# A change to a kernel

A Trainium2 kernel in raw Bass. Each change is traced through the code before it is run; then its result is given, and at the end why.

## The inputs

From the reference program:

~~~python
D_MODEL = 1024
BATCH = 1
SEQ = 512
DEPTH = 1
N_META = 16
CONV_WIDTH = 3
D_CONV = D_MODEL
CONV_GROUPS = 16
SB_HEAD_DIM = 64
SB_HEADS = 16
D_ATTN = SB_HEADS * SB_HEAD_DIM
N_BRANCH = 2
D_IN = 3 * D_CONV + 3 * D_ATTN + N_BRANCH * D_MODEL
D_FF = 2816
Q_BLOCK = 128
RMS_EPS = 1e-6
CHUNK = 64
SSM_WIDTH = 1024
SSM_GROUP = 16
SSM_GROUPS = SSM_WIDTH // SSM_GROUP
SSM_STATE = 64
DT_MIN = 1e-3
DT_MAX = 1e-1
MLA_HEADS = 16
QK_NOPE = 64
QK_ROPE = 32
V_HEAD = 64
Q_LORA = 256
KV_LORA = 256
MLA_WIDTH = MLA_HEADS * V_HEAD
ROPE_BASE = 10000.0
EPS = 1e-6
IN_SPLITS = (SSM_WIDTH, SSM_WIDTH, Q_LORA, KV_LORA, QK_ROPE, MLA_WIDTH, D_MODEL, D_MODEL)
IN_WIDTH = sum(IN_SPLITS)
_drawn_inputs = setup_inputs
def setup_inputs(seed=0):
    out = dict(first_inputs(seed))
    for name, value in second_inputs(seed + 1).items():
        if name != "x":
            out[name + "_2"] = value
    return out
def setup_inputs(seed=0):
    import zlib
    import numpy as np
    out = dict(_drawn_inputs(seed))
    spreads = {}
    factors = {'b_gate': 8.0,
     'b_ada_2': 6.686,
     'g_pre_2': 8.0,
     'ssm_log_dt_2': 34.12,
     'ssm_a_re_2': 64.0,
     'ssm_a_im_2': 24.296,
     'ssm_b_re_2': 36.664,
     'ssm_b_im_2': 37.4,
     'ssm_c_re_2': 35.4,
     'ssm_c_im_2': 37.784,
     'b_glu_2': 62.835,
     'g_q_norm_2': 8.0,
     'g_kv_norm_2': 8.0,
     'g_post_2': 50.31}
    for name, (base, spread) in spreads.items():
        noise = np.random.default_rng([zlib.crc32(name.encode()), seed]).standard_normal(out[name].shape)
        drawn = base * np.exp(spread * noise) if base else spread * noise
        out[name] = __import__('jax').numpy.asarray(drawn.astype(out[name].dtype))
    for name, factor in factors.items():
        out[name] = (out[name] * factor).astype(out[name].dtype)
    return out
~~~

## The kernel

This version passes the check below. Parts that the changes do not touch are left out, as marked.

~~~python
from contextlib import ExitStack
import concourse.bass as bass
from concourse import mybir
import numpy as np
F32 = mybir.dt.float32
F32R = mybir.dt.float32r
I32 = mybir.dt.int32
ALU = mybir.AluOpType
ACT = mybir.ActivationFunctionType
AX = mybir.AxisListType
P = 128
D = 1024
DT = D // P
META = 16
SEQ = 512
# ... lines 16 to 22 left out
FT = FF // P
# ... lines 24 to 59 left out
SCORE = 1440
# ... lines 61 to 67 left out
SUB = 8
NC = SEQ // SUB
PAIRS = GROUPS // 2
PT_ = PAIRS // DT
GT = GROUPS // DT
LATT = 256 // P
# ... lines 74 to 135 left out
def build(nc, weights, cond, params, tokens, bmat, cmat, positions, out):
    ctx = ExitStack()
    with ctx:
        def sem(name):
            return ctx.enter_context(nc.semaphore(name))
# ... lines 141 to 147 left out
        U = [40960 + UNIT * k for k in range(9)]
# ... lines 149 to 174 left out
        M1 = M0 + 4 * SCORE + 5120
        CT = sb("CT", [P, L1], M1)
        VT = sb("VT", [P, L1], M1 + 2112)
        CV = sb("CV", [P, L1], M1 + 4224)
        PP = sb("PP", [P, L1 + 2], M1 + 6336)
        RB = sb("RB", [P, 2, L1], M1 + 8480)
        SQ = sb("SQ", [P, 2, L1], M1 + 12704)
        KS = [KS0, sb("KS1", [P, KPAD], M1 + 12704, F32R)]
        M2 = M1 + 16928
        IDENT = sb("IDENT", [P, P], M2)
        ONES = sb("ONES", [P, P], M2 + 512)
        STAGE = sb("STAGE", [P, 2, P], M2 + 1024)
        NTRI = sb("NTRI", [P, P], M2 + 2048, F32R)
        NONE = sb("NONE", [P, P], M2 + 2560, F32R)
        CR = sb("CR", [P, 16], M2 + 3072)
        CHL = sb("CHL", [P, DT, 2], M2 + 3136, F32R)
        MST = sb("MST", [48, P], M2 + 1024)
        NP = params.shape[1]
        RSTD = sb("RSTD", [P, 8], M2 + 3200)
        PRM = sb("PRM", [P, NP], M2 + 3360)
        M3 = -(-(M2 + 3360 + NP * 4) // 32) * 32
        MB = sb("MB", [P, 24], M3)
        GG = sb("GG", [P, 16], M3 + 96)
        LATER = sb("LATER", [P, 432], M1 + 8480)
        GH = sb("GH", [P, 432], M1 + 8480 + 1728, F32R)
# ... lines 200 to 208 left out
        US = sb("US", [P, GROUPS, NC], V[2])
# ... lines 210 to 222 left out
        assert V[8] + 24576 + 4096 <= M2
        GST = sb("GST", [P, S2], M3 + 160)
        SA1 = sb("SA1", [P, L1], M1 + 4224)
# ... lines 226 to 231 left out
        def places(start, end):
            at = [start]
            def place(name, shape, dt=F32):
                size = 4 * int(np.prod(shape[1:]))
                t = sb(name, shape, at[0], dt)
                at[0] += -(-size // 32) * 32
                assert at[0] <= end, name
                return t
            return place, at
        place, at5 = places(V[5], V[6])
        UT = place("UT", [P, 2, SUB, NC])
# ... lines 243 to 248 left out
        assert tables_at + 4 * PAIRS * (4 * 8 + SUB + 1) == M1
        place, _ = places(tables_at, M1)
        WAR_ = place("WAR_", [P, PAIRS, 8])
        WAI = place("WAI", [P, PAIRS, 8])
        WBR = place("WBR", [P, PAIRS, 8])
        WBI = place("WBI", [P, PAIRS, 8])
        PWI = place("PWI", [P, PAIRS, SUB + 1])
        place, _ = places(M3 + 160 + 2048, 212800)
        PWR = place("PWR", [P, PAIRS, SUB + 1])
        MAG, COS, SIN, FR, FI = (place(f"PAR{i}", [P, PAIRS]) for i in range(5))
        place, _ = places(U[4], U[5])
        DTT, LRDT, THETA, TURNS, SINH, ABR, ABI, DEN, PT1, PT2, NUM = (place(f"SM{i}", [P, PAIRS]) for i in range(11))
        TS = place("TS", [P, 2, 4 * PAIRS])
        BM = place("BM", [P, 2, PAIRS, GP])
        C1 = place("C1", [P, PAIRS, GP])
        C2 = place("C2", [P, PAIRS, GP])
        BQ = [place(f"BQ{x}", [P, PAIRS, GP]) for x in range(2)]
        place, _ = places(U[5], U[3] + FT * SEQ * 4)
        RVR = place("RVR", [P, PAIRS, SUB])
        RVI = place("RVI", [P, PAIRS, SUB])
        BQR = [place(f"BQR{k}", [P, PT_, GP, SUB]) for k in range(2)]
        BQI = [place(f"BQI{k}", [P, PT_, GP, SUB]) for k in range(2)]
        BQ_ALIVE = (U[4] - U[3]) // (SEQ * 4)
        assert BQ_ALIVE == 8
        place, _ = places(M1 + 8480, M1 + 8480 + 4 * L1)
        TURN = [place(f"TURN{i}", [P, PAIRS]) for i in range(4)]
# ... lines 275 to 280 stand in the diff
        K1 = place("K1", [P, PT_, SUB + 1, GP])
        K2 = place("K2", [P, PT_, SUB + 1, GP])
        CQR = place("CQR", [P, PT_, SUB + 1, GP])
        CQI = place("CQI", [P, PT_, SUB + 1, GP])
        place, at6 = places(V[6], tables_at)
        BBR = place("BBR", [P, PAIRS, GP])
        BBI = place("BBI", [P, PAIRS, GP])
        YT = place("YT", [P, SUB, PT_, GP])
        DD = place("DD", [P, GROUPS, GP])
        CPR = [place(f"CPR{k}", [P, PT_, SUB + 1, GP]) for k in range(3)]
        CPI = [place(f"CPI{k}", [P, PT_, SUB + 1, GP]) for k in range(3)]
        GS = place("GS", [GP, GT * P])
# ... lines 293 to 300 stand in the diff
        V2 = place("V2", [P, PT_, NC])
        MT = place("MT", [P, PT_, NC])
        SR = [place(f"SR{k}", [P, PT_, NC + 1]) for k in range(2)]
        SI = [place(f"SI{k}", [P, PT_, NC + 1]) for k in range(2)]
        place, at8 = places(V[2], V[3])
        LQH = place("LQH", [P, LATT * S2], F32R)
        LQL = place("LQL", [P, LATT * S2], F32R)
        LKH = place("LKH", [P, LATT * S2], F32R)
        LKL = place("LKL", [P, LATT * S2], F32R)
        place, at9 = places(V[5], V[6])
        Q2H = [place(f"Q2H{x}", [P, S2], F32R) for x in range(2)]
        Q2L = [place(f"Q2L{x}", [P, S2], F32R) for x in range(2)]
        K2H = [place(f"K2H{x}", [P, S2], F32R) for x in range(2)]
        K2L = [place(f"K2L{x}", [P, S2], F32R) for x in range(2)]
        LATF = sb("LATF", [P, 2 * LATT * S2], V[6])
        place, at10 = places(V[8], M2)
        TAB = place("TAB", [P, S2])
        RO = place("RO", [P, S2])
        POSI = sb("POSI", [P, S2], V[8] + 2048, I32)
        PTH = place("PTH", [P, 4, S2], F32R)
        PTL = place("PTL", [P, 4, S2], F32R)
        V2H = place("V2H", [P, 4 * P], F32R)
        V2L = place("V2L", [P, 4 * P], F32R)
        PB = place("PB", [P, 2, S2])
        VZ = place("VZ", [P, S2])
        MX = place("MX", [P, 8])
        NM = place("NM", [P, 8])
        SU = place("SU", [P, 8])
        RC = place("RC", [P, 8])
        R2 = sb("R2", [P, S2], M2 + 1024)
        mod_dram = nc.dram_tensor("mod_dram", (2, 24 * P), F32).ap()
        u_dram = nc.dram_tensor("u_dram", (D, SUB, NC), F32).ap()
# ... lines 333 to 338 stand in the diff
        Z = nc.alloc_psum_tensor("Z", [P, 1536], F32)
        ZT = nc.alloc_psum_tensor("ZT", [P, 512], F32)
        PTB = [Z[:, 1024:1536], ZT[:]]
        YP = Z[:, 1024:1536]
        JV = [halves(j[:])[:, :, 0:HALF] for j in J]
        JK = [halves(j[:])[:, :, 0:HALFK] for j in J]
        ZC = Z[:, 1024:1032]
        def token_blocks(width):
            n = 4 if width <= SEQ else 6
            return n, width // n
        def spread_out(e, width):
            if width > SEQ:
                return halves(Z[:, 0:1024])[:, :, 0:width // 2]
            return Z[:, 512 * (e % 2):512 * (e % 2) + width]
        g_pre, g_mix, g_pref, g_ffn, b_gate, cw_mix, cw_ffn = (PARAM[k] for k in (
            "g_pre_mix", "g_post_mix", "g_pre_ffn", "g_post_ffn", "b_gate", "conv_w_mix", "conv_w_ffn"))
        (a_bada, a_gpre2, a_gpost2, a_glat, a_bglu, a_are, a_aim, a_ldt, a_d, a_inv, a_sgn) = (PARAM[k] for k in (
            "b_ada", "g_pre_2", "g_post_2", "g_lat", "b_glu", "a_re", "a_im", "log_dt", "ssm_d", "inv_freq", "sign"))
        in_landed = sem("in_landed")
        x_landed = sem("x_landed")
        h_landed = sem("h_landed")
        w_landed = [sem(f"w_landed{s}") for s in range(RAW)]
        w_hi = sem("w_hi")
        w_lo = sem("w_lo")
        job_done = sem("job_done")
# ... lines 364 to 369 left out
        sq_done = sem("sq_done")
# ... lines 371 to 373 left out
        r_spread = sem("r_spread")
        xf_ready = sem("xf_ready")
        xh_ready = sem("xh_ready")
        xl_ready = sem("xl_ready")
# ... lines 378 to 405 left out
        m_lo = sem("m_lo")
        u_copied = sem("u_copied")
        fconv_step = sem("fconv_step")
        gelu_done = sem("gelu_done")
        f_hi = sem("f_hi")
        f_lo = sem("f_lo")
        down_done = sem("down_done")
        stored = sem("stored")
        zeroed_pool = sem("zeroed_pool")
        res_saved = sem("res_saved")
        mat_landed = sem("mat_landed")
        mod_rows = sem("mod_rows")
        mod_turned = sem("mod_turned")
        mod_saved = sem("mod_saved")
        mod_landed = sem("mod_landed")
        setup = sem("setup")
        trig_in = sem("trig_in")
        trig_out = sem("trig_out")
        ut_copied = sem("ut_copied")
        u_stored = [sem(f"u_stored{k}") for k in range(2)]
        us_landed = [sem(f"us_landed{k}") for k in range(2)]
        pool_step = sem("pool_step")
        cm_landed = sem("cm_landed")
        nci_ready = sem("nci_ready")
        cq_ready = sem("cq_ready")
# ... lines 431 to 436 stand in the diff
        bp_landed = [sem(f"bp_landed{k}") for k in range(2)]
        dd_ready = sem("dd_ready")
        pow_ready = sem("pow_ready")
        bt_turned = sem("bt_turned")
        g_done = sem("g_done")
        tk_landed = sem("tk_landed")
        b_done = sem("b_done")
        s_ready = sem("s_ready")
        y_done = sem("y_done")
        tk_zeroed = sem("tk_zeroed")
        tables_ready = sem("tables_ready")
        ygelu = sem("ygelu")
        yt_turned = sem("yt_turned")
        y_half = sem("y_half")
        yg_ready = sem("yg_ready")
        pos_landed = sem("pos_landed")
        pattern = sem("pattern")
        up_done = sem("up_done")
        q_top = sem("q_top")
        rope_ready = sem("rope_ready")
        rope_hi = sem("rope_hi")
        q_ready = sem("q_ready")
        kr_ready = sem("kr_ready")
        k_hi = sem("k_hi")
        kr_hi = sem("kr_hi")
# ... lines 462 to 496 left out
        def _(sp):
# ... lines 498 to 520 left out
            def mix(m):
                for k, row in enumerate((2, 3, 6, 7, 4, 5, 8, 9)):
# ... lines 523 to 531 left out
                s = n % RAW
                sp.wait_ge(w_lo, val(n - RAW + 1))
                sp.dma_start(WR[:, s, :], weights[n]).then_inc(w_landed[s], 16)
            for m in range(DT):
                load_one(N_OUT + 2 + 2 * m)
                load_one(N_OUT + 3 + 2 * m)
                if m == 0:
                    sp.wait_ge(job_done, N_OUT)
                sp.dma_start(H[:, m * L1:(m + 1) * L1], x_view[:, m]).then_inc(h_landed, 16)
                if m == 0:
                    sp.dma_start(BM[:], bmat).then_inc(mat_landed, 16)
                if m == 5:
                    store_mod(2 * D, 4 * P, DT + 1)
            load_weights(N_UP + 2)
            store_mod(2 * D + 4 * P, 4 * P, DT + 2)
            stream(N_UP + 4, N_UP + 8)
            sp.wait_ge(mod_saved, 16 * (DT + 2))
            sp.dma_start(MST[:], mod_dram.rearrange("r (x p) -> (r x) p", p=P)).then_inc(mod_landed, 16)
            stream(N_UP + 8, N_U)
            for m in range(3):
                load_one(N_U + m)
            sp.wait_ge(h_ready, 2 * DT)
            sp.dma_start(res_dram, H[:].rearrange("p (m t) -> p m t", m=DT)[:, :, META:]).then_inc(res_saved, 16)
            def load_cp(m):
                for x, dst in enumerate((CPR[m % 3], CPI[m % 3])):
                    sp.dma_start(dst[:].rearrange("p a i q -> p (a i q)"), cp_dram[m, x]).then_inc(cp_landed[m % 3], 16)
# ... lines 558 to 563 stand in the diff
            def load_us(half):
                for k in range(2):
                    sp.wait_ge(u_stored[k], val(16 * (2 * half + 2)))
                g = slice(half * GROUPS // 2, (half + 1) * GROUPS // 2)
                src = u_dram.rearrange("(g p) j c -> (p j) g c", p=GP)
                sp.dma_start(US[:, g], src[:, g]).then_inc(us_landed[half], 16)
            for m in range(3, DT):
                load_one(N_U + m)
                if m >= 4:
                    store_u(m - 4)
                if m == 4:
                    sp.wait_ge(bb_stored, 32)
                    for x, dst in enumerate((BBR, BBI)):
                        sp.dma_start(dst[:].rearrange("p a q -> p (a q)"), bb_dram[x]).then_inc(bb_landed, 16)
                if m in (5, 6):
                    sp.wait_ge(bq_stored[0], 16 * DT)
                    sp.wait_ge(bq_stored[1], 16 * DT)
                    sp.wait_ge(cq_stored[0], 16 * DT)
                    sp.wait_ge(cq_stored[1], 16 * DT)
                    load_bp(m - 5)
# ... lines 584 to 589 stand in the diff
                load_one(N_SSM + k)
                if k == 0:
                    load_us(0)
                store_u(4 + k)
            def load_kernel(m):
                t = t_turned(m) + 1
                sp.wait_ge(read_out[slot(t)], nth(t) + 1)
                if positive(m - 1):
                    sp.wait_ge(y_done, val(m - 1))
                sp.wait_ge(tk_zeroed, m % 2 + 1)
                src = GS[:].rearrange("p (g n) -> p g n", g=GT)
                for j in range(SUB):
                    sp.dma_start(TK[m % 2][j::SUB, :, j * GP:], src[:, :, 0:P - j * GP]).then_inc(tk_landed, 16)
            load_kernel(0)
            load_us(1)
            for m in range(DT):
                if N_SSM + 4 + m < N_ATT:
                    load_one(N_SSM + 4 + m)
                if m + 2 < DT:
                    sp.wait_ge(bt_turned, m + 1)
                    load_bp(m + 2)
                if m >= 1 and m + 2 < DT:
                    sp.wait_ge(y_done, m)
# ... lines 613 to 618 stand in the diff
            def store_gate(m):
                m = as_lin(m)
                sp.wait_ge(raw_gate, val(2 * m + 1))
                sp.dma_start(gate_dram[cols(m, 1)].rearrange("a p n -> (a p) n"), GST[:]).then_inc(gate_stored, 16)
            def attend(m):
                load_row(N_ATT + 4 * m, ROW_ATT + 2 * m)
                load_row(N_ATT + 4 * m + 1, ROW_ATT + 2 * m + 1)
                if positive(m):
                    store_gate(m - 1)
                load_row(N_ATT + 4 * m + 2, ROW_MERGE + 4 * m)
                load_row(N_ATT + 4 * m + 3, ROW_MERGE + 4 * m + 1)
            repeat(sp, DT, 1, attend)
            def load_gate(m, x):
                sp.dma_start(GSB[x][:], gate_dram[cols(m, 1)].rearrange("a p n -> (a p) n"))\
                  .then_inc(gate_landed[x], 16)
            def glu(m):
                load_row(N_GLU + 2 * m, ROW_GLU + 2 * m)
                load_row(N_GLU + 2 * m + 1, ROW_GLU + 2 * m + 1)
            glu(0)
            store_gate(DT - 1)
            repeat(sp, DT - 1, 1, lambda i: glu(i + 1))
            sp.wait_ge(gate_stored, 16 * DT)
            sp.wait_ge(job_done, N_GLU)
            for x in range(2):
                load_gate(x, x)
# ... lines 644 to 662 left out
        def _(pe):
            def job(n, t, xh, xl, ready=None, before=0, start=0, half=HALF):
# ... lines 665 to 669 left out
                for k in range(8):
                    w = slice(k * P, (k + 1) * P)
                    if ready is not None:
                        pe.wait_ge(ready, before + k + 1)
                    for i, (ws, xs) in enumerate(((WH, xh), (WH, xl), (WL, xh))):
                        for h in range(2):
                            a = k * L1 + start + h * half
                            mm = pe.matmul(o[:, 512 * h:512 * h + half], ws[:, s, w], xs[:, a:a + half],
                                           start=(k == 0 and i == 0), stop=(k == 7 and i == 2))
                mm.then_inc(job_done, 1)
            def real(n, t):
# ... lines 681 to 683 left out
                for k in range(8):
                    w = slice(k * P, (k + 1) * P)
                    for i, (ws, xs) in enumerate(((WH, XH), (WH, XL), (WL, XH))):
                        mm = pe.matmul(J[t % 2][:, 0:SEQ], ws[:, n % SPLIT, w], xs[:, k * L1 + META:(k + 1) * L1],
                                       start=(k == 0 and i == 0), stop=(k == 7 and i == 2))
                mm.then_inc(job_done, 1)
            def ada(n, width, first, last, before):
# ... lines 691 to 697 left out
                for k in range(tiles):
                    for i, ws in enumerate((WH, WL)):
                        mm = pe.matmul(ZT[0:2, 0:width], CHL[:, k0 + k], ws[:, s, k * width:(k + 1) * width],
# ... lines 701 to 722 left out
            def spread(e, width):
# ... lines 724 to 726 left out
                for b in range(n):
                    if width > SEQ:
                        half, at = b // 3, b % 3 * w
                        dst, first = o[:, half, at:at + w], at == 0
                    else:
                        dst, first = o[:, b * w:(b + 1) * w], b == 0
                    mm = pe.matmul(dst, RSTD[0:w, b:b + 1].to_broadcast([w, P]), IDENT[0:w, 0:w],
                                   start=first, stop=True, skip_group_check=True)
                mm.then_inc(r_spread, 1)
# ... lines 736 to 739 left out
            def scores(h):
                h = as_lin(h)
                r = slice(64 * (h % 2), 64 * (h % 2) + 64)
# ... lines 743 to 777 left out
            def values(h, t):
# ... lines 779 to 786 left out
                for kt, a, b, c in parts:
                    half = a // HALF
                    at = 512 * half - HALF * half
                    for vs, ps in ((VH, AH), (VH, AL), (VL, AH)):
                        mm = pe.matmul(o[:, at + a:at + b], vs[:, kt * P:(kt + 1) * P], ps[:, c + a:c + b],
# ... lines 792 to 830 left out
            job(N_MIX, T_MIX + 1, XH, XL, xl_ready)
# ... lines 832 to 855 left out
            def up(i):
                first = i.reg is None and i.base == 0
                job(N_UP + 2 * i, T_UP + 2 * i, XH, XL, xl_ready if first else None, DT, start=LIVE, half=HALFK)
                real(N_UP + 2 * i + 1, T_UP + 2 * i + 1)
            repeat(pe, FT, 2, up)
            for m in range(DT):
                t = T_DOWN + m
                pe.wait_ge(read_out[slot(t)], nth(t))
                for k in range(FT):
                    b = FT * m + k
                    n, w = N_DOWN + b // 8, slice(b % 8 * P, (b % 8 + 1) * P)
# ... lines 867 to 870 left out
                    for i, (ws, xs) in enumerate(((WH, FH), (WH, FL), (WL, FH))):
                        mm = pe.matmul(J[t % 2][:, 0:SEQ], ws[:, n % SPLIT, w], xs[:, k * SEQ:(k + 1) * SEQ],
# ... lines 873 to 887 left out
            def job2(n, t, xh, xl, ready=None, before=0):
# ... lines 889 to 892 left out
                for k in range(8):
                    w = slice(k * P, (k + 1) * P)
                    if ready is not None:
                        pe.wait_ge(ready, before + k + 1)
                    for i, (ws, xs) in enumerate(((WH, xh), (WH, xl), (WL, xh))):
                        mm = pe.matmul(o[:, 0:S2], ws[:, s, w], xs[:, k * S2:(k + 1) * S2],
# ... lines 899 to 903 left out
            for m in range(DT - 1):
                job2(N_U + m, t_u(m), X2H, X2L, xl_ready if m == 0 else None, 2 * DT)
            def half_rows(x):
                return slice(64 * x, 64 * x + 64)
            def states_in(m):
# ... lines 909 to 911 left out
                for x, b in enumerate((BPR[m % 2], BPI[m % 2])):
# ... lines 913 to 921 left out
                for g in range(GT):
                    pr, r = g // 2, half_rows(g % 2)
                    for x, (bb, cp) in enumerate(((BBR, CPR[m % 3]), (BBI, CPI[m % 3]))):
# ... lines 925 to 933 left out
                for g in range(GT):
                    pr, r = g // 2, half_rows(g % 2)
                    for x in range(2):
                        at = 512 * (m % 2) + PT_ * NC * x + NC * pr
                        mm = pe.matmul(Z[r, at:at + NC], BT[:, x, P * pr + 64 * (g % 2):P * pr + 64 * (g % 2) + 64],
                                       US[:, GT * m + g], start=True, stop=True, skip_group_check=True)
                mm.then_inc(b_done, 1)
            def turn_y(m):
# ... lines 942 to 944 left out
                for i in range(SUB):
                    for x in range(2):
                        r = half_rows(x)
                        mm = pe.matmul(ZT[r, NC * i:NC * (i + 1)], YT[r, i].rearrange("p a q -> p (a q)"), IDENT[r, r],
# ... lines 949 to 952 left out
            for m in range(DT):
# ... lines 954 to 965 left out
                pe.wait_ge(s_ready, val(m + 1))
                for odd in range(2):
                    for x, (cp, st) in enumerate(((CPR[m % 3], SR[m % 2]), (CPI[m % 3], SI[m % 2]))):
                        for g in (odd, PT_ + 1 - odd, odd + 2, PT_ + 3 - odd):
                            pr, r, at = g // 2, half_rows(g % 2), P * (g % PT_)
                            mm = pe.matmul(YP[half_rows(g // PT_), at:at + P], st[r, pr, 0:NC],
# ... lines 972 to 988 left out
            pe.wait_ge(xl_ready, 3 * DT + LATT)
            def attend(m):
                n, t, h = N_ATT + 4 * m, T_ATT + 8 * m, 2 * m
                s = n % SPLIT
                def gate(j, first, last):
# ... lines 994 to 998 left out
                    for k in range(first, last):
                        w = slice(k * P, (k + 1) * P)
                        for i, (ws, xs) in enumerate(((WH, X2H), (WH, X2L), (WL, X2H))):
                            mm = pe.matmul(o, ws[:, (n + 2 + j) % SPLIT, w], xs[:, k * S2:(k + 1) * S2],
# ... lines 1003 to 1005 left out
                def up(j, turn, xh, xl):
                    pe.wait_ge(read_out[slot(turn)], nth(turn))
                    for k in range(LATT):
                        w = slice((LATT * j + k) * P, (LATT * j + k + 1) * P)
                        for i, (ws, xs) in enumerate(((WH, xh), (WH, xl), (WL, xh))):
                            mm = pe.matmul(J[turn % 2][:, 0:S2], ws[:, s, w], xs[:, k * S2:(k + 1) * S2],
# ... lines 1012 to 1017 left out
                if m.reg is None and m.base == 0:
                    pe.wait_ge(xl_ready, 3 * DT + 2 * LATT)
# ... lines 1020 to 1022 left out
                def score(u):
# ... lines 1024 to 1026 left out
                    for a, (qs, ks) in enumerate(((Q2H, K2H), (Q2H, K2L), (Q2L, K2H))):
# ... lines 1028 to 1038 left out
                def values2(x):
# ... lines 1040 to 1042 left out
                    for j in range(4):
                        for a, (vs, ps) in enumerate(((V2H, PTH), (V2H, PTL), (V2L, PTH))):
                            mm = pe.matmul(J[(t + 6 + x) % 2][:, P * j:S2], vs[:, P * j:P * (j + 1)],
                                           ps[:, j, P * j:], start=(j == 0 and a == 0), stop=(j == 3 and a == 2),
# ... lines 1047 to 1061 left out
                def z_m(first, last):
                    for k in range(first, last):
                        w = slice(k * P, (k + 1) * P)
                        for i, (ws, xs) in enumerate(((WH, X2H), (WH, X2L), (WL, X2H))):
                            mm = pe.matmul(J[(t + 5) % 2][:, 0:S2], ws[:, (n + 1) % SPLIT, w],
# ... lines 1067 to 1104 left out
        def _(act):
# ... lines 1106 to 1191 left out
            def head_out(h, m, t):
                h = as_lin(h)
                r = slice(64 * (h % 2), 64 * (h % 2) + 64)
# ... lines 1195 to 1240 left out
            def gates(m):
                n = N_GATE + 4 * m
                first = m.base == 0 and m.reg is None
                for j, g in enumerate((CT, CV)):
# ... lines 1245 to 1297 left out
                split_hi(n + 3)
                act.wait_ge(job_done, val(as_lin(n) + 1))
                if positive(3 * i):
                    act.wait_ge(fconv_step, val(3 * i))
                act.activation(halves(PP[:, 0:KEPT]), JK[as_lin(t) % 2], ACT.Copy).then_inc(read_out[t % 2], 1)
                split_hi(n + 4)
                act.wait_ge(fconv_step, val(3 * i + 3))
                if i.base or i.reg is not None:
                    act.wait_ge(read_out[slot(t - 1)], nth(t - 1) + 1)
                act.activation(VT[:, 0:SEQ], CV[:, 0:SEQ], ACT.Gelu_apprx_tanh).then_inc(gelu_done, 1)
                act.wait_ge(read_out[slot(t + 1)], nth(t + 1) + 1)
                act.activation(FH[:, cols(i * SEQ, SEQ)], CT[:, 0:SEQ], ACT.Copy).then_inc(f_hi, 1)
            repeat(act, BQ_ALIVE, 2, up)
            act.wait_ge(bq_ready, DT)
            for k in range(2):
                act.wait_ge(bq_stored[k], 16 * DT)
            act.wait_ge(bb_stored, 32)
            repeat(act, FT - BQ_ALIVE, 2, lambda i: up(i + BQ_ALIVE))
            n = N_DOWN + SPLIT - 1
            for m in range(DT):
                t = T_DOWN + m
                while n < down_slots_after(m):
                    split_hi(n)
                    n += 1
                if m % 4 == 3:
                    act.wait_ge(job_done, val(N_DOWN + FT * (m + 1) // 8))
# ... lines 1324 to 1329 stand in the diff
                q = as_lin(q)
                act.wait_ge(sq_summed, val(q - 1))
                return act.activation(SQ[:, q % 2, 0:S2], src, ACT.Square).then_inc(sq_done, 1)
            def result2(n, t):
                act.wait_ge(job_done, val(as_lin(n) + 1))
                return J[as_lin(t) % 2][:, 0:S2]
            for m in range(DT):
                act.wait_ge(h_ready, val(DT + m + 1))
                square2(Q_PRE2 + m, H[:, m * L1 + META:(m + 1) * L1])
            root(4, S2)
            for m in range(DT):
                act.wait_ge(xf_ready, val(2 * DT + m + 1))
                act.activation(X2H[:, m * S2:(m + 1) * S2], [CT, VT][m % 2][:, 0:S2], ACT.Identity,
                               bias=MB[:, m:m + 1]).then_inc(xh_ready, 1)
            def kernel_out(m):
                t = t_turned(m)
                act.wait_ge(bt_turned, val(m + 1))
                if positive(m):
                    act.wait_ge(b_done, val(m))
                act.activation(BT[:].rearrange("p x n -> p (x n)"), J[t % 2][:], ACT.Copy)\
                   .then_inc(read_out[t % 2], 1)
                act.wait_ge(g_done, val(m + 1))
                if positive(16 * SUB * m):
                    act.wait_ge(tk_landed, val(16 * SUB * m))
                act.activation(GS[:].rearrange("p (r x n) -> p x r n", x=2, n=P),
                               J[(t + 1) % 2][0:GP, :].rearrange("p (x r n) -> p x r n", x=2, n=P), ACT.Copy)\
# ... lines 1356 to 1394 left out
            for k in range(4):
# ... lines 1396 to 1405 left out
                dst = (LQH, LKH)[k // LATT]
                act.activation(dst[:, k % LATT * S2:(k % LATT + 1) * S2], [CT, VT][k % 2][:, 0:S2], ACT.Copy)\
# ... lines 1408 to 1472 left out
            for m in range(DT):
                s = slice(m * S2, (m + 1) * S2)
# ... lines 1475 to 1514 left out
        def _(dve):
            def split_lo(n):
# ... lines 1517 to 1520 left out
                dve.tensor_tensor(WL[:, n % SPLIT, :], WR[:, n % RAW, :], WH[:, n % SPLIT, :].bitcast(F32),
                                  ALU.subtract).then_inc(w_lo, 1)
            def low(dst, src, hi):
                return dve.tensor_tensor(dst, src, hi.bitcast(F32), ALU.subtract)
# ... lines 1525 to 1538 left out
            def rooted(e, width):
                dve.wait_ge(r_spread, val(e + 1))
# ... lines 1541 to 1543 left out
            def normed(src, g, e, r, count, start=0):
                def normed_lo(k):
                    s = slice(k * L1 + start, (k + 1) * L1)
                    dve.wait_ge(xh_ready, val(count * DT + k + 1))
                    low(XL[:, s], [CT, VT][k % 2][:, 0:L1 - start], XH[:, s]).then_inc(xl_ready, 1)
                for m in range(DT):
                    if m >= 2:
                        dve.wait_ge(xl_ready, val(count * DT + m - 1))
# ... lines 1552 to 1564 left out
            def q_lo(m, t):
                dve.wait_ge(qk_hi, val(2 * m + 1))
                for x in range(2):
                    r, other = slice(64 * x, 64 * x + 64), slice(64 - 64 * x, P - 64 * x)
                    ins = dve.scalar_tensor_tensor(out=halves(QS[x][other]), in0=JV[as_lin(t) % 2][r], scalar=0.125,
                                                   in1=halves(QS[x][r]).bitcast(F32), op0=ALU.mult, op1=ALU.subtract)
# ... lines 1571 to 1612 left out
            def head_out(h, m, t):
                h, t = as_lin(h), as_lin(t)
                r = slice(64 * (h % 2), 64 * (h % 2) + 64)
# ... lines 1616 to 1711 left out
            def link(ins):
                steps[0] += 1
                ins.then_inc(setup, 1)
                dve.wait_ge(setup, steps[0])
# ... lines 1716 to 1719 left out
            def cmul(o_r, o_i, a_r, a_i, b_r, b_i, t1, t2):
                mul(t1, a_r, b_r)
                mul(t2, a_i, b_i)
                add(o_r, t1, t2, ALU.subtract)
                mul(t1, a_r, b_i)
                mul(t2, a_i, b_r)
                add(o_i, t1, t2)
            def reduce_angle(x, n):
                link(dve.tensor_scalar(n, x, float(1 / (2 * np.pi)), MAGIC, ALU.mult, ALU.add))
                link(dve.tensor_scalar(n, n, MAGIC, None, ALU.subtract))
# ... lines 1730 to 1733 left out
            def parameters(part):
# ... lines 1735 to 1740 left out
                if part == 2:
# ... lines 1742 to 1750 left out
                    link(dve.tensor_scalar(NUM[:], ABR[:], 1.0, None, ALU.subtract))
                if part == 3:
# ... lines 1753 to 1758 left out
                    add(FI[:], PT1[:], PT2[:], ALU.subtract)
# ... lines 1760 to 1764 left out
                if part in (4, 5):
                    for k in ((1, 2), (4,))[part - 4]:
                        w = [P, PAIRS, k]
                        t1_, t2_ = (TS[:, x, 0:PAIRS * k].rearrange("p (a b) -> p a b", b=k) for x in range(2))
                        cmul(PWR[:, :, k + 1:2 * k + 1], PWI[:, :, k + 1:2 * k + 1],
                             PWR[:, :, k:k + 1].to_broadcast(w), PWI[:, :, k:k + 1].to_broadcast(w),
# ... lines 1771 to 1785 left out
            def add_normed(f, stride, g, r, count, start):
                for m in range(DT):
                    s = slice(m * L1 + start, (m + 1) * L1)
# ... lines 1789 to 1833 left out
            dve.wait_ge(mod_turned, 1)
            link(dve.tensor_tensor(MB[:], ZT[:, 0:24], PRM[:, a_bada:a_bada + 24], ALU.add))
            link(dve.tensor_tensor(MB[:], MB[:], ZT[:, 24:48], ALU.add))
            link(dve.scalar_tensor_tensor(out=GG[:, 0:8], in0=MB[:, 8:16], scalar=1.0, in1=PRM[:, a_gpre2:a_gpre2 + 8],
                                          op0=ALU.add, op1=ALU.mult))
            link(dve.tensor_tensor(GG[:, 8:16], MB[:, 16:24], PRM[:, a_gpost2:a_gpost2 + 8], ALU.mult))
            dve.wait_ge(h_ready, 2 * DT)
            r = root(4, Q_PRE2 + DT, HALFS)
            def low2(m):
                dve.wait_ge(xh_ready, val(2 * DT + m + 1))
                s = slice(m * S2, (m + 1) * S2)
                dve.scalar_tensor_tensor(out=X2L[:, s], in0=[CT, VT][m % 2][:, 0:S2], scalar=MB[:, m:m + 1],
                                         in1=X2H[:, s].bitcast(F32), op0=ALU.add, op1=ALU.subtract).then_inc(xl_ready, 1)
            for x in range(2):
                dve.wait_ge(cq_stored[x], 16 * DT)
            for m in range(DT):
                if m >= 2:
                    dve.wait_ge(xl_ready, val(2 * DT + m - 1))
                dve.scalar_tensor_tensor(out=[CT, VT][m % 2][:, 0:S2], in0=r, scalar=GG[:, m:m + 1],
                                         in1=H[:, m * L1 + META:(m + 1) * L1],
                                         op0=ALU.mult, op1=ALU.mult).then_inc(xf_ready, 1)
                if m:
                    low2(m - 1)
            low2(DT - 1)
            split_lo(N_U + 3)
# ... lines 1859 to 1871 stand in the diff
                mul(V1[:], br, wc)
                mul(V2[:], bi, ws)
                add(VR[:], V1[:], V2[:])
                mul(V1[:], bi, wc)
                mul(V2[:], br, ws)
                add(VI[:], V1[:], V2[:], ALU.subtract)
                flat = [x[:].rearrange("p a c -> p (a c)") for x in (MT, VR, VI, V1, V2)]
                link(dve.tensor_tensor_scan(flat[3], flat[0], flat[1], 0.0, ALU.mult, ALU.add))
                link(dve.tensor_tensor_scan(flat[4], flat[0], flat[2], 0.0, ALU.mult, ALU.add))
                if positive(m - 1):
                    dve.wait_ge(y_done, val(m - 1))
                mul(VR[:], V1[:], wc)
                mul(VI[:], V2[:], ws)
                add(SR[m % 2][:, :, 1:], VR[:], VI[:], ALU.subtract)
                mul(VR[:], V1[:], ws)
                mul(VI[:], V2[:], wc)
                dve.tensor_tensor(SI[m % 2][:, :, 1:], VR[:], VI[:], ALU.add).then_inc(s_ready, 1)
                dve.wait_ge(s_ready, m + 1)
            for m in range(DT):
                if m >= 2:
                    split_lo(N_U + 3 + m)
                dve.wait_ge(ut_copied, val(m + 1))
                dve.nop().then_inc(read_out[t_u(m) % 2], 1)
                if m == 1:
                    for k in range(2):
                        link(dve.memset(SR[k][:, :, 0:1], 0.0))
                        link(dve.memset(SI[k][:, :, 0:1], 0.0))
                    for x in range(2):
                        r, w = slice(64 * x, 64 * x + 64), [64, GROUPS, GP]
                        dve.tensor_tensor(DD[r], IDENT[r, 64 * x:64 * x + GP].unsqueeze(1).to_broadcast(w),
                                          PRM[r, a_d:a_d + GROUPS].unsqueeze(2).to_broadcast(w),
# ... lines 1903 to 1921 left out
            def low_lat(k):
                dve.wait_ge(xh_ready, val(3 * DT + k + 1))
                s = slice(k % LATT * S2, (k % LATT + 1) * S2)
                low((LQL, LKL)[k // LATT][:, s], [CT, VT][k % 2][:, 0:S2], (LQH, LKH)[k // LATT][:, s]).then_inc(xl_ready, 1)
            def latent(first, r):
                for k in range(first, first + LATT):
                    if k >= 2:
                        dve.wait_ge(xl_ready, val(3 * DT + k - 1))
# ... lines 1930 to 1953 left out
            def attend(m):
# ... lines 1955 to 1996 left out
                def gated(x):
                    r = slice(64 * x, 64 * x + 64)
# ... lines 1999 to 2023 left out
            for m in range(DT):
                s = slice(m * S2, (m + 1) * S2)
# ... lines 2026 to 2070 left out
            for m in range(DT):
                s = slice(m * S2, (m + 1) * S2)
# ... lines 2073 to 2076 left out
        def _(pool):
# ... lines 2078 to 2108 left out
            def link(ins):
                steps[0] += 1
                ins.then_inc(pool_step, 1)
                pool.wait_ge(pool_step, steps[0])
            def tt(o, x, y, op=ALU.mult):
                return pool.tensor_tensor(o, x, y, op)
            gather_squares(Q_MIX, SA1, KEPT)
            pool.wait_ge(pow_ready, 1)
            def turned(o_r, o_i, a_r, a_i, b_r, b_i, t1, t2):
                link(tt(t1, a_r, b_r))
                link(tt(t2, a_i, b_i))
                link(tt(o_r, t1, t2, ALU.subtract))
                link(tt(t1, a_r, b_i))
                link(tt(t2, a_i, b_r))
                link(tt(o_i, t1, t2, ALU.add))
            pool.wait_ge(mat_landed, 16)
            wide = [P, PAIRS, GP]
            turned(BQ[0][:], BQ[1][:], FR[:].unsqueeze(2).to_broadcast(wide), FI[:].unsqueeze(2).to_broadcast(wide),
# ... lines 2127 to 2132 left out
            def inputs(m):
                ps = slice(PT_ * m, PT_ * (m + 1))
                w = [P, PT_, GP, SUB]
                rr, ri = (x[:, ps].unsqueeze(2).to_broadcast(w) for x in (RVR, RVI))
                bbr, bbi = (x[:, ps].unsqueeze(3).to_broadcast(w) for x in BQ)
# ... lines 2138 to 2141 left out
                link(tt(k1, bbr, rr))
                link(tt(k2, bbi, ri))
                link(tt(BQR[m % 2][:], k1, k2, ALU.subtract))
                pool.dma_start(bp_dram[m, 0], BQR[m % 2][:].rearrange("p a q j -> p (a q j)")).then_inc(bq_stored[m % 2], 16)
                link(tt(k1, bbr, ri))
                link(tt(k2, bbi, rr))
                tt(BQI[m % 2][:], k1, k2, ALU.add).then_inc(bq_ready, 1)
                pool.wait_ge(bq_ready, m + 1)
                pool.dma_start(bp_dram[m, 1], BQI[m % 2][:].rearrange("p a q j -> p (a q j)")).then_inc(bq_stored[m % 2], 16)
            for m in range(DT):
                inputs(m)
            m8 = MAG[:]
            for _ in range(3):
                link(tt(m8, m8, m8))
            turns = [(COS[:], SIN[:]), (TURN[0][:], TURN[1][:]), (TURN[2][:], TURN[3][:])]
            def square_turn(k):
                turn, twice = (turns[0] if i == 0 else turns[1 + i % 2] for i in (k, k + 1))
                turned(*twice, *turn, *turn, TU1[:], TU2[:])
            for k in range(3):
                square_turn(k)
            for number, (wr, wi) in ((3, (WBR, WBI)), (6, (WAR_, WAI))):
                link(pool.memset(wr[:, :, 0:1], 1.0))
                link(pool.memset(wi[:, :, 0:1], 0.0))
                for k in (1, 2, 4):
                    w = [P, PAIRS, k]
                    t1_, t2_ = (TUW[:, x, 0:PAIRS * k].rearrange("p (a b) -> p a b", b=k) for x in range(2))
                    ur, ui = turns[1 + number % 2]
                    turned(wr[:, :, k:2 * k], wi[:, :, k:2 * k],
                           ur.unsqueeze(2).to_broadcast(w), ui.unsqueeze(2).to_broadcast(w),
                           wr[:, :, 0:k], wi[:, :, 0:k], t1_, t2_)
                    if number < 8:
# ... lines 2173 to 2178 stand in the diff
            pool.wait_ge(nci_ready, 1)
            def outputs(m):
                ps = slice(PT_ * m, PT_ * (m + 1))
                w = [P, PT_, SUB + 1, GP]
                pr, pi = (x[:, ps].unsqueeze(3).to_broadcast(w) for x in (PWR, PWI))
                cr, nci = CM[:, 0, ps].unsqueeze(2).to_broadcast(w), NCI[:, ps].unsqueeze(2).to_broadcast(w)
                link(tt(K1[:], cr, pr))
                link(tt(K2[:], nci, pi))
                if m:
                    pool.wait_ge(cq_stored[0], 16 * m)
                tt(CQR[:], K1[:], K2[:], ALU.add).then_inc(cq_ready, 1)
                pool.wait_ge(cq_ready, 2 * m + 1)
                pool.dma_start(cp_dram[m, 0], CQR[:].rearrange("p a i q -> p (a i q)")).then_inc(cq_stored[0], 16)
                link(tt(K1[:], nci, pr))
                link(tt(K2[:], cr, pi))
                if m:
                    pool.wait_ge(cq_stored[1], 16 * m)
                tt(CQI[:], K1[:], K2[:], ALU.subtract).then_inc(cq_ready, 1)
                pool.wait_ge(cq_ready, 2 * m + 2)
                pool.dma_start(cp_dram[m, 1], CQI[:].rearrange("p a i q -> p (a i q)")).then_inc(cq_stored[1], 16)
            outputs(0)
            for m in range(1, DT):
                outputs(m)
                if m < DT - 1:
                    gather_one(Q_FFN, m, SA1, SEQ)
# ... lines 2204 to 2231 left out
def interleave(*ws):
    return np.concatenate([w[:, None] for w in ws], axis=1)
INV_FREQ = np.tile(np.power(np.float32(10000.0), -np.arange(0, ROPE, 2, dtype=np.float32) / np.float32(ROPE)), 8)
SIGN = np.concatenate([np.full(64, 0.5), np.tile(np.repeat([-1.0, 1.0], 16), 2)]).astype(np.float32)
def kernel(**inputs):
# ... lines 2237 to 2301 left out
    aps = [nc.dram_tensor(n, x.shape, mybir.dt.from_np(x.dtype), kind="ExternalInput").ap()
           for n, x in arrays.items()]
    out = nc.dram_tensor("out", (D, SEQ), F32, kind="ExternalOutput").ap()
# ... lines 2305 to 2307 left out
~~~

## The check

Each version is built for the chip and then run in the instruction-level simulator with its race detector on. The run must end, and the outputs must be finite and agree with the reference within bounds. A version can fail by a data race, a semaphore race, a deadlock, NaN or inf, wrong values, a read of memory that it has not written, or a refusal by the build. The simulator fills memory that was never written with NaN and refuses most reads of bytes that still belong to an earlier tile.

## Change 1, to the kernel above

~~~diff
--- before.py
+++ after.py
@@ -275,6 +275,11 @@
         TU1 = place("TU1", [P, PAIRS])
         TU2 = place("TU2", [P, PAIRS])
         TUW = place("TUW", [P, 2, 4 * PAIRS])
+        place, _ = places(M1 + 12704, M2)
+        WQC = place("WQC", [P, PT_, 8, 8])
+        WQS = place("WQS", [P, PT_, 8, 8])
+        WK1 = place("WK1", [P, PT_, 8, 8])
+        WK2 = place("WK2", [P, PT_, 8, 8])
         place, _ = places(U[1], U[2])
         CM = place("CM", [P, 2, PAIRS, GP])
         NCI = place("NCI", [P, PAIRS, GP])
@@ -293,8 +298,8 @@
         BPR = [BPR, place("BPR1", [P, PT_, GP, SUB])]
         BPI = [BPI, place("BPI1", [P, PT_, GP, SUB])]
         place, at7 = places(M1, M2)
-        WC = place("WC", [P, PT_, 8, 8])
-        WS = place("WS", [P, PT_, 8, 8])
+        WC = [place(f"WC{k}", [P, PT_, 8, 8]) for k in range(2)]
+        WS = [place(f"WS{k}", [P, PT_, 8, 8]) for k in range(2)]
         VR = place("VR", [P, PT_, NC])
         VI = place("VI", [P, PT_, NC])
         V1 = place("V1", [P, PT_, NC])
@@ -333,6 +338,7 @@
         res_dram = nc.dram_tensor("res_dram", (P, DT, S2), F32).ap()
         cp_dram = nc.dram_tensor("cp_dram", (DT, 2, P, PT_ * (SUB + 1) * GP), F32).ap()
         bb_dram = nc.dram_tensor("bb_dram", (2, P, PAIRS * GP), F32).ap()
+        wt_dram = nc.dram_tensor("wt_dram", (DT, 2, P, PT_ * NC), F32).ap()
         bp_dram = nc.dram_tensor("bp_dram", (DT, 2, P, PT_ * SUB * GP), F32).ap()
         gate_dram = nc.dram_tensor("gate_dram", (DT, P, S2), F32).ap()
         J = [nc.alloc_psum_tensor(f"J{s}", [P, 1024], F32) for s in range(2)]
@@ -431,6 +437,9 @@
         cq_stored = [sem(f"cq_stored{x}") for x in range(2)]
         cp_landed = [sem(f"cp_landed{k}") for k in range(3)]
         bq_ready = sem("bq_ready")
+        wq_ready = sem("wq_ready")
+        wq_stored = [sem(f"wq_stored{x}") for x in range(2)]
+        wt_landed = [sem(f"wt_landed{k}") for k in range(2)]
         bb_stored = sem("bb_stored")
         bb_landed = sem("bb_landed")
         bq_stored = [sem(f"bq_stored{k}") for k in range(2)]
@@ -558,6 +567,9 @@
             def load_bp(m):
                 for x, dst in enumerate((BPR[m % 2], BPI[m % 2])):
                     sp.dma_start(dst[:].rearrange("p a q j -> p (a q j)"), bp_dram[m, x]).then_inc(bp_landed[m % 2], 16)
+            def load_turns(m):
+                for x, dst in enumerate((WC[m % 2], WS[m % 2])):
+                    sp.dma_start(dst[:].rearrange("p a b c -> p (a b c)"), wt_dram[m, x]).then_inc(wt_landed[m % 2], 16)
             def store_u(m):
                 sp.wait_ge(ut_copied, val(m + 1))
                 sp.dma_start(u_dram[m * P:(m + 1) * P], UT[:, m % 2]).then_inc(u_stored[m % 2], 16)
@@ -584,6 +596,11 @@
                     load_cp(m - 5)
                 if m == 7:
                     load_cp(2)
+                    sp.wait_ge(wq_stored[0], 16 * DT)
+                    sp.wait_ge(wq_stored[1], 16 * DT)
+                    sp.wait_ge(xl_ready, 3 * DT)
+                    load_turns(0)
+                    load_turns(1)
             sp.wait_ge(res_saved, 16)
             sp.wait_ge(xl_ready, 3 * DT)
             for k in range(4):
@@ -613,6 +630,9 @@
                     load_cp(m + 2)
                 if m + 1 < DT:
                     load_kernel(m + 1)
+                if m + 2 < DT:
+                    sp.wait_ge(s_ready, m + 1)
+                    load_turns(m + 2)
             for n in range(N_SSM + 4 + DT, N_ATT):
                 load_one(n)
             sp.dma_start(POSI[:], positions.partition_broadcast(P)).then_inc(pos_landed, 16)
@@ -1324,6 +1344,9 @@
                 else:
                     act.wait_ge(down_done, val(m + 1 - m // 4))
                 act.activation(F2[:, m * SEQ:(m + 1) * SEQ], J[t % 2][:, 0:SEQ], ACT.Copy)
+                if m == 0:
+                    for x in range(2):
+                        act.wait_ge(wq_stored[x], 16 * DT)
                 square(Q_FFN + m, halves(J[t % 2][:, 0:SEQ]), HALFS)
             root(3, SEQ)
             def square2(q, src):
@@ -1859,13 +1882,10 @@
             split_lo(N_U + 4)
             def states(m):
                 ps = slice(PT_ * m, PT_ * (m + 1))
-                w4 = [P, PT_, 8, 8]
-                cmul(WC[:], WS[:], WAR_[:, ps].unsqueeze(3).to_broadcast(w4), WAI[:, ps].unsqueeze(3).to_broadcast(w4),
-                     WBR[:, ps].unsqueeze(2).to_broadcast(w4), WBI[:, ps].unsqueeze(2).to_broadcast(w4),
-                     VR[:].rearrange("p a (b c) -> p a b c", b=8), VI[:].rearrange("p a (b c) -> p a b c", b=8))
                 link(dve.tensor_copy(MT[:], MAG[:, ps].unsqueeze(2).to_broadcast([P, PT_, NC])))
                 link(dve.memset(MT[:, :, 0:1], 0.0))
-                wc, ws = (x[:].rearrange("p a b c -> p a (b c)") for x in (WC, WS))
+                wc, ws = (x[m % 2][:].rearrange("p a b c -> p a (b c)") for x in (WC, WS))
+                dve.wait_ge(wt_landed[m % 2], 32 * (m // 2 + 1))
                 dve.wait_ge(b_done, val(m + 1))
                 br, bi = (Z[:, 512 * (m % 2) + PT_ * NC * x:512 * (m % 2) + PT_ * NC * (x + 1)]
                           .rearrange("p (a c) -> p a c", a=PT_) for x in range(2))
@@ -2173,6 +2193,27 @@
                         square_turn(number)
                     number += 1
             pool.nop().then_inc(tables_ready, 1)
+            def chunk_turns(m):
+                ps = slice(PT_ * m, PT_ * (m + 1))
+                w4 = [P, PT_, 8, 8]
+                ar, ai = (x[:, ps].unsqueeze(3).to_broadcast(w4) for x in (WAR_, WAI))
+                br, bi = (x[:, ps].unsqueeze(2).to_broadcast(w4) for x in (WBR, WBI))
+                link(tt(WK1[:], ar, br))
+                link(tt(WK2[:], ai, bi))
+                if m:
+                    pool.wait_ge(wq_stored[0], 16 * m)
+                tt(WQC[:], WK1[:], WK2[:], ALU.subtract).then_inc(wq_ready, 1)
+                pool.wait_ge(wq_ready, 2 * m + 1)
+                pool.dma_start(wt_dram[m, 0], WQC[:].rearrange("p a b c -> p (a b c)")).then_inc(wq_stored[0], 16)
+                link(tt(WK1[:], ar, bi))
+                link(tt(WK2[:], ai, br))
+                if m:
+                    pool.wait_ge(wq_stored[1], 16 * m)
+                tt(WQS[:], WK1[:], WK2[:], ALU.add).then_inc(wq_ready, 1)
+                pool.wait_ge(wq_ready, 2 * m + 2)
+                pool.dma_start(wt_dram[m, 1], WQS[:].rearrange("p a b c -> p (a b c)")).then_inc(wq_stored[1], 16)
+            for m in range(DT):
+                chunk_turns(m)
             pool.wait_ge(job_done, N_DOWN)
             pool.dma_start(CM[:], cmat).then_inc(cm_landed, 16)
             pool.wait_ge(cm_landed, 16)
~~~

### Trace

1. The hunks in order.
   - Allocation: WQC, WQS, WK1, WK2 `[P, PT_, 8, 8]` at M1+12704.
   - Allocation: WC and WS become pairs in the M1 area, so VR, VI, V1, V2, MT, SR and SI move up 2048 bytes.
   - DRAM: `wt_dram` (DT, 2, P, PT_*NC).
   - Semaphores: wq_ready, wq_stored[2], wt_landed[2].
   - sp: `load_turns(m)`; trips 0 and 1 at `m == 7`, trip m+2 in the state loop after a wait on s_ready.
   - act: a wait on wq_stored before the first square of Q_FFN.
   - dve: `states` loses its `cmul` and waits on wt_landed.
   - pool: `chunk_turns(m)` for eight m after tables_ready.

2. Shapes. GROUPS = 1024/16 = 64, PAIRS = 32, PT_ = 4, NC = 64. One WQ tile is 4*64*4 = 1024 bytes; four take 4096. The window M2 - (M1+12704) is 16928 - 12704 = 4224, so `assert at[0] <= end` holds. A `wt_dram[m, x]` row has 4*64 = 256 floats, which matches "p (a b c)" = 4*8*8.

3. The M1 area in bytes from M1: WC0, WC1, WS0, WS1 end at 4096; VR 4096, VI 5120, V1 6144, V2 7168, MT 8192 to 9216. SR and SI are 4*65*4 = 1040, padded to 1056: SR0 9216, SR1 10272, SI0 11328, SI1 12384 to 13440. That is under 16928. SI1 now runs into SQ (12704 on), where the old top was 11392. This is taken up in step 9.

4. Pool arithmetic. `tt(WK1[:], ar, br)`, `tt(WK2[:], ai, bi)`, subtract; then ar*bi and ai*br, add. The removed `cmul` gave o_r = ar*br - ai*bi and o_i = ar*bi + ai*br with WAR_ broadcast on the last axis and WBR on the middle one; `unsqueeze(3)` and `unsqueeze(2)` keep that. All operands are SBUF and fp32, legal on GPSIMD. The tables come from `turned` and `link(pool.memset(...))`, each of whose instructions is waited through pool_step, so every Q7 core has finished before chunk_turns reads.

5. Pool hazards. Trip m = 0: WK1 and WK2 linked, WQC subtract raises wq_ready to 1, `pool.wait_ge(wq_ready, 2 * m + 1)`, store. WK1 is rewritten only after that wait, so the subtract has read it. WQS raises wq_ready to 2, waited, stored. Trip 1 rewrites WK1 after that, and WQC after `wq_stored[0]` >= 16. Trip 7 waits 112 = 16*7, then wq_ready 15 and 16. Only one DMA is in flight on each wq_stored semaphore, so no mixing of partial increments arises. The Trainium skill's warning that consecutive Pool instructions are no barrier between cores is met by the links, and in any case each op keeps its partition.

6. Does the WQ scratch meet earlier data in SQ or KS1? KS1 serves the first attention; pool passes `mat_landed`, whose DMA was issued behind `sp.wait_ge(job_done, N_OUT)`. The first-norm squares of Q_MIX, all but the last, are gathered by pool itself in `gather_squares(Q_MIX, SA1, KEPT)`. The pre-FFN squares come later, and the lines that raise pow_ready are left out. TURN0 lies at M1+8480, the first RB half, and pool writes it before chunk_turns; if norm 2 spreads into that half, TURN already needs pool behind norm 2, which is behind its squares. The printed lines show no contrary access, so this remains an unproven order rather than a fault.

7. Later data in SQ: act's next square is Q_FFN at m = 0, now behind `act.wait_ge(wq_stored[x], 16 * DT)` for both x. The last store of each follows the wq_ready waits, so WK1 and WK2 reads are over too. Printed `up` lines on act use PP, CT, CV, VT and FH, not SQ. Can the wait hang? chunk_turns waits only on pool's own work and its DMAs, and it stands before `pool.wait_ge(job_done, N_DOWN)`. It closes.

8. sp's first loads write CT and VT bytes (M1 to M1+4096). `sp.wait_ge(xl_ready, 3 * DT)` covers the eight `low2` reads; each low2 waited for xh_ready, so act's reads are done as well. Could sp hang at m = 7? `store_u(0)` at m = 4 already waits ut_copied 1, which follows a job over all eight X2 tiles, so xl_ready is at 24 by then. The DRAM rows are complete through wq_stored = 128 on both. The next CT and VT use is `latent`, placed after the state code on DVE.

9. Moved tiles. MT at 8192 to 9216 covers part of RB0, which no line reads. VR to V2 lie over SA1 and PP; SA1's sums fed root 3 before that. SI1 at 12704 to 13440 overlaps the first 736 bytes of SQ slot 0. Q_PRE2 squares were consumed before root 4, and SI1's first write, `dve.memset(SI[k]...)` at m = 1, follows ut_copied 2. Could the latent squares come while SI1 of m = 7 is still read by PE? Act's printed latent block follows its kernel_out loop. LATF overlays BBR, BBI and YT, so latent results must not be evacuated while those are in use. PE's printed latent waits come after its m loop, and TensorE matmuls complete in program order, so job_done of a job issued after that loop implies the SI reads. The exact job line is left out, and this is the thinner of the two placements.

10. DVE reads. m = 0 waits wt_landed[0] >= 32, two DMAs of 16. m = 2 waits 64, m = 7 waits wt_landed[1] >= 128: four pairs 1, 3, 5, 7. The full sum is always demanded, so partial increments of a pair cannot satisfy it. The next pair on a semaphore is issued only after s_ready, hence after that slot's earlier wait was met.

11. Overwrite of WC[m % 2]: sp waits s_ready m+1. The increment sits on the add of VR and VI in states(m); the eight muls reading wc and ws before it are followed by waits, as the retained `mul` and `add` are the helper calls around `link`. The definition is left out, but the retained chain reads VR immediately after writing it, which fits. The last load is at m = 5, trip 7.

12. Deadlock in the sp loop. At trip m, sp waits s_ready m+1 after `load_kernel(m + 1)`. That load already waits on kernel_out(m+1), whose BT copy waits `b_done` m+1, so states(m)'s matmuls are done. states(m) further needs trip m's turns, loaded at trip m-2 or before the loop, and y_done m-1, fed by kernels already loaded. Splits ahead of the jobs are held by the SPLIT ring, and sp issues `load_one(N_SSM + 4 + m)` before its s_ready wait of trip m, so DVE cannot require a weight that sp has yet to load. It closes.

13. The removed `cmul` used VR and VI as scratch; `mul(V1[:], br, wc)` and later lines write V1, V2, VR, VI before reading them. No wait went with it except its own links, whose step numbers are counted at build time. MT's rewrite follows linked scans of the previous trip.

14. Weighing: no certain fault appears. Counts, values, sizes and the cycle of waits agree. The riskiest new access is pool's scratch over SQ, closed afterwards by act's wait on wq_stored 128 and beforehand only by the unprinted pow_ready chain; second is SI1 over SQ, closed by PE order. If something breaks, a data race on SQ is the likeliest form. The forecast is a pass.

Verdict before the run: it passes the check (chance of passing: 81 in 100).

### Result

The version failed with a data race.

~~~text
RaceCondition: Single-core race (core 0)
WRITE(WK1_176) without proper synchronization with prior op READ(SQ_82) which is PE instruction #5611, but this WRITE is only synchronized with PE instructions through #5494.
Prior Instruction I-3438 :  PE Matmult wait:S[sq_done]>=24 out=[dt.float32@Z_set+1024:[[1536, 86], [1, 1]]] in=[dt.float32@ONES_85_set:[[128, 128], [1, 1]], dt.float32@SQ_82_set+528:[[1056, 128], [1, 86]]] start_tensor_calc=False stop_tensor_calc=True tile_size=(128, 128) tile_position=(0, 0) 
Current Instruction I-12275 :  PL TensorTensor out=[dt.float32@WK1_176_set:[[256, 128], [1, 256]]] in=[dt.float32@WAR__133_set:[[256, 128], [1, 32], [0, 8]], dt.float32@WBR_135_set:[[256, 128], [8, 4], [0, 8], [1, 8]]] op=AluOpType.mult  update:S[pool_step]++1
~~~

## Trying a fix

The prior op is a PE matmul, `READ(SQ_82)`, PE #5611: it waits `S[sq_done]>=24` and reads from element 528 of SQ, the start of slot 1. The current op is pool's `tt(WK1[:], ar, br)`, ordered behind PE only through #5494. WK1 holds bytes 2048 to 3072 from M1+12704; slot 1 starts at 2112, so they overlap. The 24th square is likely the last of the pre-FFN norm, number 2, since Q_FFN goes with `root(3, SEQ)`. Nothing between `tables_ready` and `chunk_turns(0)` waits for it; the change's window over SQ set the fault off. Pool has to pass that norm's sums before its first scratch write. One wait before the loop covers all four tiles; act's `wq_stored` wait already closes the other side.

~~~diff
--- before.py
+++ after.py
@@ -2213,4 +2213,5 @@
                 pool.wait_ge(wq_ready, 2 * m + 2)
                 pool.dma_start(wt_dram[m, 1], WQS[:].rearrange("p a b c -> p (a b c)")).then_inc(wq_stored[1], 16)
+            pool.wait_ge(r_spread, 3)
             for m in range(DT):
                 chunk_turns(m)
~~~

`rooted` waits `r_spread` at e + 1, so 3 is the spread of norm 2. It is a PE matmul after that norm's sums, so PE #5611 and the squares it awaited are ordered before pool's write. The next increment is PE's too, after the counted ones. Nothing printed before that spread needs the chunk turns, so no wait cycle shows. The risks are left-out norm numbering and a hidden fault at the moved SI1 or the earlier CT and VT overwrite. Chance of passing: 84 in 100.

The patched version passed the check.

The run confirms that the order behind norm 2's spread removes the reported race, and that no wait cycle or other fault follows in the simulator; the patched version was not run on a chip. The patch cures the fault and keeps the whole change. It waits for the spread, which comes after the last sum. The norm's number was inferred past left-out lines. No other place to mend shows.

## Why change 1 failed

The rule that decides the case is that bytes reused by another engine need an order, here a wait, from the last earlier accesses to the first new write. The Trainium skill's overview calls unsynchronized concurrent access to the same memory a real hazard, and states that engines synchronize only through semaphores. Before the change no printed pool scratch lay over these bytes, and the turns were built later by `cmul` on the vector engine. A chip could sum WK1 bytes in place of squares if the two overlap in time.

The trace in hindsight. Step 6 went wrong. It asked the right question about earlier data in SQ, found the order "unproven", and still let the pass stand. Its support was that TURN, at `M1+8480`, already needs pool behind norm 2. That would follow only if norm 2 spreads into the first RB half, which no printed line shows, and the message denies the order it would give.

The printed wait on `mat_landed` does not give the order either, and the lines that raise `pow_ready` are left out. `sp.dma_start(BM[:], bmat).then_inc(mat_landed, 16)` is issued beside the H loads, behind `sp.wait_ge(job_done, N_OUT)`, so this wait releases pool without waiting for the pre-FFN norm. The diff guards SQ only for the squares after `chunk_turns`; no added wait guards those before.

Step 7 checked only that later side. Step 14 named SQ as the likeliest race but ranked it below a pass. The second placement it doubted, SI1 over SQ, stands unchanged in the patched version, which passed the check. The byte sums and semaphore counts of steps 2, 3, 5 and 10 hold.

To carry over. When new scratch on one engine reuses another buffer's bytes, find an order for both sides: the last earlier accesses must be ordered before the first scratch write, just as the next owner's write must follow the last scratch read.
